# Transformer forward pass with windowed attention, MLP, FFN, pooling and convolution blocks

A Trainium2 kernel in raw Bass, and a series of changes to it. Each change is traced through the code, then its result is given.

The kernel carries 256 tokens of width 1024 through a chain of residual blocks held in `res`. Weight slabs arrive in a ring of five `raw` slots; the scalar engine makes the high part `w_hi`, the vector engine the low part `w_lo`, and the tensor engine multiplies them into the PSUM tensors `up_ps` and `acc`. Transposes go through the two banks of `tr_ps`, counted by `tr_ready` and `tr_read`. The attention block works on 16 items, four for each of four head pairs: `scores`, `logits`, `probs`, `normalise`, `turn_probs`, `copy_probs` and `attend` hand each item from engine to engine. In the MLP, qkv and FFN phases, `load_ada` and `ada` stream a second weight matrix through the two halves of `ada_raw`; order between engines, and between dependent instructions of the scalar or the vector engine, comes from counted semaphores.

## The inputs

The reference program's inputs, by name, type and shape:

~~~text
x: float32 [1, 256, 1024]
mix_norm_g: float32 [2, 1024]
mlp_norm_g: float32 [2, 1024]
final_norm_g: float32 [1024]
a_w_in: float32 [1, 1024, 2048]
a_ln_g: float32 [1, 1024]
a_ln_b: float32 [1, 1024]
a_w_s: float32 [1, 8, 128, 128]
a_b_s: float32 [1, 8, 128]
a_w_out: float32 [1, 1024, 1024]
b_w_qkv: float32 [1, 1024, 4608]
b_w_out: float32 [1, 512, 1024]
rel_bias: float32 [32, 24]
w_up: float32 [2, 1024, 4096]
w_down: float32 [2, 4096, 1024]
c_2: float32 [1, 1024]
ada_w_2: float32 [2, 1024, 9216]
ada_b_2: float32 [2, 9216]
norm_g_2: float32 [2, 3, 1024]
ffn_w_in_2: float32 [2, 2, 1024, 5632]
ffn_w_out_2: float32 [2, 2, 2816, 1024]
pool_w_2: float32 [1, 4, 256, 256]
pool_scale_2: float32 [1, 1024]
conv_w_in_2: float32 [1, 1024, 3072]
conv_w_2: float32 [1, 3, 1024]
conv_w_out_2: float32 [1, 1024, 1024]
final_g_2: float32 [1024]
~~~

## The kernel

This version passes the check below. Parts that the changes do not touch are left out, as marked.

~~~python
from contextlib import ExitStack
import math
import numpy as np
import concourse.bass as bass
from concourse import mybir
ALU = mybir.AluOpType
ACT = mybir.ActivationFunctionType
AX_X = mybir.AxisListType.X
F32 = mybir.dt.float32
F32R = mybir.dt.float32r
P = 128
D = 1024
KT = D // P
TOKENS = 256
TT = TOKENS // P
SLAB = 2048
UPK = 4
UPN = SLAB // UPK
DOWNK = SLAB // D
RING = 5
LEAD = 3
FILL = 4
NORM_FILLS = TT * KT // FILL
EPS = 1e-6
D_FF = 4 * D
D_FF_2 = ((8 * D // 3 + 255) // 256) * 256
HALF = UPN // 2
COLS = D // 2
MLP_CHUNKS = D_FF // UPN
FFN_CHUNKS = D_FF_2 // HALF
HEADS = 8
HD = 64
WINDOWS = ((128, 1), (512, 4), (2048, 16))
NG = len(WINDOWS)
PAIRS = HEADS // 2
ITEMS = 4 * PAIRS
GROUP_AT = ((0, 1, 2), (2, 0, 1))
N_BUCKETS = 32
VLEN = 3 * P
NEG_INF = -1e30
GROUPS = 8
ADA_COLS = 9 * D
ADA_UNITS = ADA_COLS // UPN
POOL_WINDOWS = (2, 4, 8, 16)
POOLS = len(POOL_WINDOWS)
CONV_W = 3
ROWS = {}
for _name, _n in (("mix", 2 * KT), ("mlp", 2 * KT), ("norm", 6 * KT), ("convw", CONV_W * KT), ("bs", GROUPS), ("c", KT)):
    ROWS[_name] = (sum(n for _, n in ROWS.values()), _n)
N_ROWS = sum(n for _, n in ROWS.values())
ADA_AT = {"mlp0": 0, "qkv": MLP_CHUNKS, "mlp1": MLP_CHUNKS + 2, "ffn0": ADA_UNITS, "ffn1": ADA_UNITS + FFN_CHUNKS - 2}
MODS = {"mlp1": (0,), "ffn0": (1, 2), "ffn1": (3,), "ffn2": (4, 5)}
MOD_FILLS = 2 * KT // FILL
GATES = {"ffn0": (0, 1), "ffn1": (2,), "ffn2": (3, 4), "ffn3": (5,)}
GATE_HALF = {sub: n for subs in GATES.values() for n, sub in enumerate(subs)}
FFN_AT = {"ffn0": 0, "ffn1": 1, "ffn2": 2, "ffn3": 3}
def attn_fill(i):
    p, r = divmod(i, 4)
    return 6 * p + (0, 1, 2, 4)[r]
# ... lines 60 to 82 left out
    def __init__(self, slab, up, tr, split, norm):
        self.slab, self.up, self.tr, self.split, self.norm = slab, up, tr, split, norm
def mid_fill(p, name, c):
    return p.tr + NORM_FILLS + TT * c + (MOD_FILLS * len(MODS.get(name, ())) if c else 0)
def plan():
    def fused(name, slabs, chunks):
        fills = NORM_FILLS + TT * chunks + MOD_FILLS * len(MODS.get(name, ()))
        return name, slabs * chunks, chunks, fills, TT * chunks, 1
# ... lines 91 to 116 left out
def build(nc, x, mix_norm_g, mlp_norm_g, final_norm_g, a_w_in, a_ln_g, a_ln_b, a_w_s, a_b_s, a_w_out,
# ... lines 118 to 121 left out
    N_SLABS = at["end"].slab
    ctx = ExitStack()
    with ctx:
        def sb(name, shape, dt=F32):
            return ctx.enter_context(nc.sbuf_tensor(name, shape, dt))
        def sem(name):
            return ctx.enter_context(nc.semaphore(name))
# ... lines 129 to 186 left out
        up_ps = ctx.enter_context(nc.psum_tensor("up_ps", [P, TT, UPN], F32))
        acc = ctx.enter_context(nc.psum_tensor("acc", [P, TT, D], F32))
        tr_ps = ctx.enter_context(nc.psum_tensor("tr_ps", [P, 2, 512], F32))
# ... lines 190 to 215 left out
        norm_ready, bank_shared = sem("norm_ready"), sem("bank_shared")
        pv_ready, o_hi, o_lo = sem("pv_ready"), sem("o_hi"), sem("o_lo")
        silu_done, ffn_mid = sem("silu_done"), sem("ffn_mid")
        mod_ready = sem("mod_ready")
# ... lines 220 to 225 left out
        NORM = {n: at[n].norm for n in ("gate_in", "mlp0", "qkv", "mlp1", "final1", "ffn0", "pool", "ffn1", "ffn2",
                                        "conv_in", "ffn3", "final2")}
        XN = {n: i for i, n in enumerate(n for n in NORM if n != "final1")}
        XT = {n: i for i, n in enumerate(n for n in XN if n not in ("pool", "final2"))}
        SUBS = ["ffn0", "pool", "ffn1", "ffn2", "conv_in", "ffn3"]
# ... lines 231 to 233 left out
        def up_src(w, s, col):
            return w[s * 512:(s + 1) * 512, bass.ds(col, UPN)].rearrange("(k p) n -> p k n", p=P)
        def load_bias(eng, h):
            e, b = h % 2, h // 2 % 2
            for j, n, count in (((0, 0, NG),), ((0, 2, 1), (1, 0, 2)))[e]:
                skew = bass.AP(tensor=bias_rows.tensor, offset=(h * NG + n) * VLEN, ap=[[1, P], [VLEN, count], [1, TOKENS]])
                eng.dma_start(bias_t[:, b, e, j:j + count], skew).then_inc(bias_landed[b], 16)
        def item(i):
            p, r = divmod(i, 4)
            return p, r // 2, r % 2
        def logits_of(t, e):
            src = xn[:, e, 0:NG * TOKENS] if t else mid[:, :, :].rearrange("p t n -> p (t n)")[:, e * NG * P:(e + 1) * NG * P]
            return src.rearrange("p (g n) -> p g n", g=NG)
        def probs_of(t, e):
            c0 = (0, 2 * NG * P)[t] + e * NG * P * (t + 1)
            return probs_n[:, c0:c0 + NG * P * (t + 1)]
        def turned_of(p, e, k):
            flat = ada_raw[:, p % 2, :]
            if k == 0:
                return flat[:, e * NG * TOKENS:(e + 1) * NG * TOKENS].rearrange("p (g n) -> p g n", g=NG)
            if e == 0:
                return flat[:, 2 * NG * TOKENS:2 * NG * TOKENS + NG * P].rearrange("p (g n) -> p g n", g=NG)
            return pre[:, p % 2, 0:NG * P].rearrange("p (g n) -> p g n", g=NG)
        @block.sync
        def _(sp):
            sp.dma_start(res[:, :, :], x.rearrange("b (t p) n -> p (b t) n", p=P)).then_inc(x_landed, 16)
# ... lines 260 to 281 left out
            def down_src(w, row):
                return w[bass.ds(row, DOWNK * P), :].rearrange("(k p) n -> p k n", p=P)
            def ffn_src(w, s, col):
                v = w[s * 512:(s + 1) * 512, :].rearrange("(k p) (h n) -> p k h n", p=P, h=2)
                return v[:, :, :, bass.ds(col, HALF)]
# ... lines 287 to 299 left out
            def mlp(name, layer):
                g = at[name].slab
                def up(g, j):
                    for s in range(2):
                        load(g + s, up_src(w_up[layer], s, j * UPN), up_view)
                def down(g, j):
                    for s in range(2):
                        load(g + s, down_src(w_down[layer], j * UPN + s * DOWNK * P), down_view)
                up(g, 0)
                for j in range(1, MLP_CHUNKS):
                    up(g + 4 * j - 2, j)
                    down(g + 4 * j, j - 1)
                down(g + 4 * MLP_CHUNKS - 2, MLP_CHUNKS - 1)
# ... lines 313 to 330 left out
            def gate_rows(layer):
                if layer:
                    sp.wait_ge(res_ready[1], 2 * NORM["ffn2"])
                for s in range(3):
                    sp.dma_start(gate_B[:, s, :], ada_b_2[layer:layer + 1, (3 * s + 2) * D:(3 * s + 3) * D]
                                 .to_broadcast([P, D])).then_inc(row_landed, 16)
# ... lines 337 to 375 left out
        def _(pool):
            nc.gpsimd.memset(flip[:, :, :], 0.0).then_inc(consts_ready, 1)
            nc.gpsimd.memset(ones[:, :], 1.0).then_inc(consts_ready, 1)
            nc.gpsimd.memset(neg_half[:, :], -0.5).then_inc(consts_ready, 1)
            pool.wait_ge(consts_ready, 3)
            nc.gpsimd.memset(rel[N_BUCKETS:N_BUCKETS + 1, :], 1.0).then_inc(consts_ready, 1)
# ... lines 382 to 389 left out
            def inverse_root(src, dst, ready):
                nc.gpsimd.tensor_tensor(dst, src, neg_half[:, 0:1], ALU.pow).then_inc(ready, 1)
            scaled = [0]
            def root_of(src, by, op, t, ready):
                nc.gpsimd.tensor_scalar(msq[:, t:t + 1], src, by, EPS, op, ALU.add).then_inc(msq_ready, 1)
                scaled[0] += 1
                pool.wait_ge(msq_ready, scaled[0])
                inverse_root(msq[:, t:t + 1], rstd[:, t:t + 1], ready)
            def norm(n, t):
                pool.wait_ge(sumsq_ready[t], 2 * n + 2)
                root_of(sumsq[:, t, 0:1], sumsq[:, t, 1:2], ALU.add, t, rstd_ready[t])
# ... lines 401 to 411 left out
        def _(act):
            def split_hi(n):
                if n < N_SLABS:
                    slot = n % RING
                    act.wait_ge(raw_landed[slot], 32 * (n // RING + 1))
                    nc.scalar.activation(w_hi[:, slot, :], raw[:, slot, :], ACT.Copy).then_inc(hi_ready, 1)
            def ahead(g):
                split_hi(g + LEAD)
            def hi_part(dst, tr):
                act.wait_ge(tr_ready, tr + 1)
                src = tr_ps[:, tr % 2, 0:dst.shape[1] * P].rearrange("p (f n) -> p f n", n=P)
                nc.scalar.activation(dst, src, ACT.Copy).then_inc(tr_hi, 1)
            def squares(n, t):
                for c in range(2):
# ... lines 426 to 447 left out
            def enter(name, gain_of, before=(), after=(), sub=None):
                norms = [NORM[name]] if name != "ffn0" else [NORM["final1"], NORM["ffn0"]]
                for g in before:
                    ahead(g)
                for n in norms:
                    squares(n, 0)
                if sub is not None:
                    act.wait_ge(mod_ready, sub + 1)
                if gain_of is not None:
                    norm_out(name, 0, gain_of)
                for n in norms:
                    squares(n, 1)
                if gain_of is not None:
                    norm_out(name, 1, gain_of)
                for g in after:
                    ahead(g)
            def vec(name, k):
                r0 = ROWS[name][0]
                return vecT[:, r0 + k:r0 + k + 1], None
            def load_ada(u, s):
                col = (u % ADA_UNITS) * UPN
                if u:
                    act.wait_ge(ada_step, 8 * u - 4 + 4 * s)
                act.dma_start(up_view(ada_raw[:, s, :]), up_src(ada_w_2[u // ADA_UNITS], s, col))\
                    .then_inc(ada_landed[s], 16)
# ... lines 473 to 500 left out
            def mlp(name):
                p = at[name]
                m0 = 0 if name == "mlp0" else MLP_CHUNKS
                unit0 = ADA_AT[name]
                def hidden(c, t, g):
                    if t == 0:
                        act.wait_ge(up0_ready, p.up + c + 1)
                    else:
                        act.wait_ge(slab_used, g + 2)
                    nc.scalar.activation(pre[:, t, :], up_ps[:, t, :], ACT.Relu).then_inc(relu_done, 1)
                    act.wait_ge(relu_done, 2 * (m0 + c) + t + 1)
                    nc.scalar.activation(mid[:, t, :], pre[:, t, :], ACT.Square).then_inc(mlp_mid, 1)
                def transposed(c):
                    for t in range(TT):
                        hi_part(hT_hi[:, :, t * P:(t + 1) * P], mid_fill(p, name, c) + t)
                def step(c, g):
                    load_ada(unit0 + c, 0)
                    ahead(g)
                    if c > 1:
                        load_ada(unit0 + c, 1)
                    for t in range(TT):
                        hidden(c, t, g)
                    if c == 1:
                        load_ada(unit0 + c, 1)
                    ahead(g + 1)
                    ahead(g + 2)
                    transposed(c)
                    ahead(g + 3)
                g = p.slab
                for s in range(2):
                    load_ada(unit0, s)
                hidden(0, 0, g)
                ahead(g)
                hidden(0, 1, g)
                ahead(g + 1)
                transposed(0)
                for c in range(1, MLP_CHUNKS):
                    step(c, g + 4 * c - 2)
            last = lambda name: at[name].slab - 1
            enter("mlp0", lambda k: vec("mlp", k), [last("mlp0") - 1], [last("mlp0")])
            mlp("mlp0")
            enter("qkv", lambda k: vec("mix", KT + k), [last("qkv") - 1], [last("qkv")])
            p = at["qkv"]
            stage = [mid, pre, xn]
            for c in range(6):
                g = p.slab + 2 * c
                ahead(g)
                for t in range(TT):
                    if t == 0:
                        act.wait_ge(up0_ready, p.up + c + 1)
                    else:
                        act.wait_ge(slab_used, g + 2)
                    nc.scalar.activation(stage[c % 3][:, t, 0:UPN], up_ps[:, t, :], ACT.Copy).then_inc(qkv_copied, 1)
                ahead(g + 1)
            for b in range(3):
                g = p.slab + 12 + 2 * b
                if b < 2:
                    load_ada(ADA_AT["qkv"] + b, 0)
                ahead(g)
                for t in range(TT):
                    if t == 0:
                        act.wait_ge(up0_ready, p.up + 6 + b + 1)
                    else:
                        act.wait_ge(slab_used, g + 2)
                    act.wait_ge(bias_stored, 16)
                    nc.scalar.activation(v_tok[:, t, b * UPN:(b + 1) * UPN], up_ps[:, t, :], ACT.Copy)\
                        .then_inc(qkv_copied, 1)
                if b < 2:
                    load_ada(ADA_AT["qkv"] + b, 1)
                    ahead(g + 1)
            p = at["attn"]
            def probs(i):
                pair, t, e = item(i)
                act.wait_ge(logit_ready, i + 1)
                pt = logits_of(t, e)[:, :, 0:P * (t + 1)]
                nc.scalar.activation(pt, pt, ACT.Exp, bias=nmx[:, i:i + 1], scale=-1.0, accum_out=den[:, i:i + 1])\
                    .then_inc(prob_ready, 1)
            def copy_probs(i):
                pair, t, e = item(i)
                if (t, e) == (0, 0) and pair >= 2:
                    act.wait_ge(pv_ready, pair - 1)
                for k in range(t + 1):
                    tr = p.tr + attn_fill(i) + k
                    act.wait_ge(tr_ready, tr + 1)
                    dst = turned_of(pair, e, k)
                    if k == 0:
                        dst = dst[:, :, t * P:(t + 1) * P]
                    nc.scalar.activation(dst, tr_ps[:, tr % 2, 0:NG * P].rearrange("p (g n) -> p g n", g=NG), ACT.Copy)\
                        .then_inc(tr_read, 1)
            def out_hi(pair):
                act.wait_ge(pv_ready, pair + 1)
                nc.scalar.activation(hT_hi[:, pair, :], up_ps[:, 1, 0:TOKENS], ACT.Copy).then_inc(o_hi, 1)
            act.wait_ge(ada_step, 8 * (ADA_AT["qkv"] + 2))
            for i in range(ITEMS):
                probs(i)
                if i >= 2:
                    copy_probs(i - 2)
                if i > 4 and i % 4 == 3:
                    out_hi(i // 4 - 1)
                if i == ITEMS - 4:
                    ahead(at["attn"].slab - 1)
            copy_probs(ITEMS - 2)
            copy_probs(ITEMS - 1)
            out_hi(PAIRS - 1)
            enter("mlp1", lambda k: vec("mlp", KT + k), [last("mlp1") - 1], [last("mlp1")])
            mlp("mlp1")
            def affine(sub):
                s = sub % 3
                return lambda k: (gain[:, s, k:k + 1], mod[:, s, k:k + 1])
            def ffn(name):
                p = at[name]
                unit0 = ADA_AT.get(name)
                def gates(c, t, g):
                    if t == 0:
                        act.wait_ge(up0_ready, p.up + c + 1)
                    else:
                        act.wait_ge(slab_used, g + 2)
                    nc.scalar.activation(pre[:, t, 0:HALF], up_ps[:, t, 0:HALF], ACT.Silu).then_inc(silu_done, 1)
                def transposed(c, f0=0):
                    for t in range(TT):
                        hi_part(hT_hi[:, f0:f0 + 2, t * P:(t + 1) * P], mid_fill(p, name, c) + t)
                def step(c, g):
                    if unit0 is not None and c >= 2:
                        load_ada(unit0 + c - 2, 0)
                    ahead(g)
                    if unit0 is not None and c >= 2:
                        load_ada(unit0 + c - 2, 1)
                    for t in range(TT):
                        gates(c, t, g)
# ... lines 630 to 664 left out
            for c in range(6):
# ... lines 666 to 675 left out
                if c == 4:
                    for k in range(KT):
                        act.wait_ge(tr_ready, at["conv_out"].tr + k + 1)
                        nc.scalar.activation(uT[:, k, CONV_W - 1:], tr_ps[:, (at["conv_out"].tr + k) % 2, 0:TOKENS],
                                             ACT.Copy).then_inc(tr_read, 1)
                if c < 5:
                    ahead(g + 1)
                g += 2
            for k in range(0, KT, 2):
                act.wait_ge(tr_read, at["conv_out"].tr + KT + k + 2)
                nc.scalar.activation(xT_hi[:, k:k + 2, :], conv[:, k:k + 2, :], ACT.Copy).then_inc(conv_hi, 1)
            for k in range(-1, 2):
                ahead(g + k)
# ... lines 689 to 692 left out
        def _(dve):
            steps = [0]
            def own(ins):
                ins.then_inc(dve_step, 1)
                steps[0] += 1
                dve.wait_ge(dve_step, steps[0])
            def split_lo(n):
                if n < N_SLABS:
                    slot = n % RING
                    dve.wait_ge(hi_ready, n + 1)
                    nc.vector.tensor_tensor(w_lo[:, slot, :], raw[:, slot, :], w_hi[:, slot, :].bitcast(F32),
                                            ALU.subtract).then_inc(lo_ready, 1)
            def ahead(g):
                split_lo(g + LEAD)
            def lo_part(hi, lo, tr, h):
                dve.wait_ge(tr_hi, h + 1)
                src = tr_ps[:, tr % 2, 0:lo.shape[1] * P].rearrange("p (f n) -> p f n", n=P)
                nc.vector.tensor_tensor(lo, src, hi.bitcast(F32), ALU.subtract).then_inc(tr_read, 1)
            def scale_tokens(n, t):
                dve.wait_ge(rstd_ready[t], n + 1)
                for c in range(2):
                    cols = slice(c * COLS, (c + 1) * COLS)
                    nc.vector.tensor_scalar(xn[:, t, cols], res[:, t, cols], rstd[:, t:t + 1], None, ALU.mult)\
                        .then_inc(xn_ready, 1)
            def norm_split(name, t, ks=range(0, KT, 2)):
                for k in ks:
# ... lines 719 to 725 left out
                    own(nc.vector.tensor_copy(hi, src))
                    nc.vector.tensor_tensor(lo, src, hi.bitcast(F32), ALU.subtract).then_inc(xT_ready, 1)
            def enter(name, products, before=(), after=(), last_norm=None):
                for c in range(2):
                    products(0, c)
                for g in before:
                    ahead(g)
                if last_norm is not None:
                    last_norm(0)
                    for c in range(2):
                        products(1, c)
                scale_tokens(NORM[name], 0)
                if last_norm is None:
                    products(1, 0)
                if name in XT:
                    norm_split(name, 0, (0, 2))
                if last_norm is None:
                    products(1, 1)
                else:
                    last_norm(1)
                if name in XT:
                    norm_split(name, 0, (4, 6))
                scale_tokens(NORM[name], 1)
                if name in XT:
                    norm_split(name, 1)
                for g in after:
                    ahead(g)
            def ada(u, s):
                col = (u % ADA_UNITS) * UPN
                dst = ada_acc[:, col:col + UPN]
                dve.wait_ge(ada_landed[s], 16 * (u + 1))
                for q in range(UPK):
                    k = s * UPK + q
                    src = ada_raw[:, s, q * UPN:(q + 1) * UPN]
                    if k == 0:
                        a = nc.vector.tensor_scalar(dst, src, cond[:, k:k + 1], None, ALU.mult)
                    else:
                        dve.wait_ge(ada_step, 8 * u + k)
                        a = nc.vector.scalar_tensor_tensor(out=dst, in0=src, scalar=cond[:, k:k + 1], in1=dst,
                                                           op0=ALU.mult, op1=ALU.add)
                    a.then_inc(ada_step, 1)
# ... lines 767 to 782 left out
            def residual(g, product, gate=None, sub=None):
                def products(t, c):
                    if sub is not None and (t, c) == (0, 0):
                        dve.wait_ge(gate_ready, sub + 1)
                    if (t, c) == (TT - 1, 1):
                        dve.wait_ge(slab_used, g + 1)
                    else:
                        dve.wait_ge(acc_ready, 3 * product + 2 * t + c + 1)
                    cols = slice(c * COLS, (c + 1) * COLS)
                    src = acc[:, t, cols]
                    if gate is not None:
                        own(nc.vector.scalar_tensor_tensor(out=xn[:, t, cols], in0=src, scalar=gate,
                                                           in1=gate_B[:, sub % 3, cols], op0=ALU.mult, op1=ALU.mult))
                        src = xn[:, t, cols]
                    nc.vector.tensor_tensor(res[:, t, cols], res[:, t, cols], src, ALU.add).then_inc(res_ready[t], 1)
                return products
# ... lines 799 to 858 left out
            def mlp(name):
                p = at[name]
                unit0 = ADA_AT[name]
                h0 = p.split
                def transposed(c):
                    for t in range(TT):
                        tiles = (slice(None), slice(None), slice(t * P, (t + 1) * P))
                        lo_part(hT_hi[tiles], hT_lo[tiles], mid_fill(p, name, c) + t, h0 + 2 * c + t)
                g = p.slab
                ahead(g)
                ada(unit0, 0)
                ahead(g + 1)
                transposed(0)
                ada(unit0, 1)
                def step(c, g):
                    for s in range(2):
                        ahead(g + s)
                        if (c, s) == (1, 0):
                            for sub in MODS.get(name, ()):
                                modulation(name, sub)
                        ada(unit0 + c, s)
                    ahead(g + 2)
                    transposed(c)
                    ahead(g + 3)
                for c in range(1, MLP_CHUNKS):
                    step(c, g + 4 * c - 2)
            enter("mlp0", residual(last("mlp0"), 0), [last("mlp0") - 1], [last("mlp0")])
            mlp("mlp0")
            enter("qkv", residual(last("qkv"), 1), [last("qkv") - 1], [last("qkv")])
            p = at["qkv"]
            tr0 = p.tr + NORM_FILLS
            for c in range(6):
                g = p.slab + 2 * c
                ahead(g)
                for n in ((), (c - 1,), (c - 1, c))[c % 3]:
                    for t in range(TT):
                        tr = tr0 + TT * n + t
                        dve.wait_ge(tr_ready, tr + 1)
                        nc.vector.tensor_copy(qkT[:, 4 * n:4 * n + 4, t * P:(t + 1) * P],
                                              tr_ps[:, tr % 2, :].rearrange("p (f n) -> p f n", n=P))\
                            .then_inc(tr_read, 1)
                ahead(g + 1)
            for b in range(3):
                g = p.slab + 12 + 2 * b
                ahead(g)
                if b < 2:
                    ada(ADA_AT["qkv"] + b, 0)
                    ahead(g + 1)
                    ada(ADA_AT["qkv"] + b, 1)
            def logits(i):
                pair, t, e = item(i)
                nk = P * (t + 1)
                if e == 0:
                    dve.wait_ge(score_ready, i // 2 + 1)
                if (t, e) == (0, 0):
                    dve.wait_ge(bias_landed[pair % 2], 48 * (pair // 2 + 1))
                if t:
                    src = acc[:, :, :].rearrange("p t n -> p (t n)")[:, e * NG * TOKENS:(e + 1) * NG * TOKENS]
                else:
                    src = (up_ps[:, 0, 0:NG * P], acc[:, 1, COLS:COLS + NG * P])[e]
                nc.vector.tensor_tensor_reduce(
                    out=logits_of(t, e)[:, :, 0:nk], in0=src.rearrange("p (g n) -> p g n", g=NG),
                    in1=bias_t[:, pair % 2, e, :, TOKENS - nk:TOKENS], scale=-HD ** -0.5, scalar=-NEG_INF, op0=ALU.add,
                    op1=ALU.min, accum_out=nmx[:, i:i + 1]).then_inc(logit_ready, 1)
            def normalise(i):
                pair, t, e = item(i)
                dve.wait_ge(prob_ready, i + 1)
                own(nc.vector.reciprocal(rden[:, i:i + 1], den[:, i:i + 1]))
                if i >= 4:
                    dve.wait_ge(tr_ready, at["attn"].tr + attn_fill(i - 4) + t + 1)
                src = logits_of(t, e)[:, :, 0:P * (t + 1)]
                nc.vector.tensor_scalar(probs_of(t, e).rearrange("p (g n) -> p g n", g=NG), src, rden[:, i:i + 1], None,
                                        ALU.mult).then_inc(norm_ready, 1)
            def out_lo(pair):
                dve.wait_ge(o_hi, pair + 1)
                nc.vector.tensor_tensor(hT_lo[:, pair, :], up_ps[:, 1, 0:TOKENS], hT_hi[:, pair, :].bitcast(F32), ALU.subtract)\
                    .then_inc(o_lo, 1)
            logits(0)
            logits(1)
            for i in range(ITEMS):
                if i + 2 < ITEMS:
                    logits(i + 2)
                normalise(i)
                if i > 4 and i % 4 == 3:
                    out_lo(i // 4 - 1)
            ahead(at["attn"].slab - 1)
            out_lo(PAIRS - 1)
            enter("mlp1", residual(last("mlp1"), 2), [last("mlp1") - 1], [last("mlp1")])
            mlp("mlp1")
            def final(name, dst, t, ready):
                dve.wait_ge(rstd_ready[t], NORM[name] + 1)
                for c in range(2):
                    cols = slice(c * COLS, (c + 1) * COLS)
                    nc.vector.scalar_tensor_tensor(out=dst[:, t, cols], in0=res[:, t, cols], scalar=rstd[:, t:t + 1],
                                                   in1=gF[:, cols], op0=ALU.mult, op1=ALU.mult).then_inc(ready, 1)
            def gate(sub):
                s = sub % 3
                half = GATE_HALF[sub]
                dve.wait_ge(gate_ps_ready, sub + 1)
# ... lines 958 to 964 left out
            def ffn(name, sub, carried=None):
                p = at[name]
                f0 = FFN_AT[name] * FFN_CHUNKS
                unit0 = ADA_AT.get(name)
                h0 = p.split
                def gated_mid(c, t):
                    dve.wait_ge(silu_done, 2 * (f0 + c) + t + 1)
                    nc.vector.tensor_tensor(mid[:, t, 0:HALF], pre[:, t, 0:HALF], up_ps[:, t, HALF:UPN],
                                            ALU.mult).then_inc(ffn_mid, 1)
                def transposed(c, f=0):
                    for t in range(TT):
                        tiles = (slice(None), slice(f, f + 2), slice(t * P, (t + 1) * P))
                        lo_part(hT_hi[tiles], hT_lo[tiles], mid_fill(p, name, c) + t, h0 + 2 * c + t)
# ... lines 978 to 1011 left out
                def rest():
                    if unit0 is not None:
                        ada(unit0 + FFN_CHUNKS - 3, 1)
                return rest
            def block_norm(t):
                dve.wait_ge(gF_landed, 16)
                final("final1", res, t, res_ready[t])
# ... lines 1019 to 1074 left out
            def conv_split(k):
                dve.wait_ge(conv_hi, k // 2 + 1)
                nc.vector.tensor_tensor(xT_lo[:, k:k + 2, :], conv[:, k:k + 2, :], xT_hi[:, k:k + 2, :].bitcast(F32),
                                        ALU.subtract).then_inc(conv_lo, 1)
            for k in range(KT):
                tr = q.tr + KT + k
# ... lines 1081 to 1098 left out
        def _(pe):
            def mm(dst, a, b, start=False, stop=False):
                return nc.tensor.matmul(dst, a, b, start=start, stop=stop, skip_group_check=True)
            def up_tile(g, s, t, qs=range(UPK), x0=None):
# ... lines 1103 to 1144 left out
            def down_slab(g, hi, lo, k0, start, ready=None):
                pe.wait_ge(lo_ready, g + 1)
                for t in range(TT):
                    if ready is not None:
                        pe.wait_ge(tr_read, ready[0] + (t + 1) * ready[1])
                    last = down_tile(g, t, hi, lo, k0, start)
                last.then_inc(slab_used, 1)
            def down_last(g, hi, lo, k0, start, ready=None, between=None, pairs=False):
                for t in range(TT):
                    if ready is not None:
                        pe.wait_ge(tr_read, ready[0] + (t + 1) * ready[1])
                    if t == 0:
                        pe.wait_ge(lo_ready, g + 1)
                        if pairs:
                            pe.wait_ge(o_lo, PAIRS // 2)
                    last = down_tile(g, t, hi, lo, k0, start)
                    if t == 1:
                        last.then_inc(slab_used, 1)
                    else:
                        pe.wait_ge(lo_ready, g + 2)
                        if pairs:
                            pe.wait_ge(o_lo, PAIRS)
                    last = down_halves(g + 1, t, hi, lo, k0 + 2, between if t else None)
                last.then_inc(slab_used, 1)
            def bank(tr):
                if tr >= 2:
                    pe.wait_ge(tr_read, tr - 1)
                return tr_ps[:, tr % 2, :]
            def turn(src, t, f0, n, tr, order=ident):
                dst = bank(tr)
                for q in range(n):
                    tile = src[:, t, (f0 + q) * P:(f0 + q + 1) * P]
                    last = nc.tensor.transpose(dst[:, q * P:(q + 1) * P], tile, order)
                last.then_inc(tr_ready, 1)
            def turn_tokens(src, f, tr):
                dst = bank(tr)
                for t in range(TT):
                    last = nc.tensor.transpose(dst[:, t * P:(t + 1) * P], src[:, t, f * P:(f + 1) * P], ident)
                last.then_inc(tr_ready, 1)
            def turn_norm(name, t):
                for b in range(KT // FILL):
                    pe.wait_ge(xn_ready, 4 * XN[name] + 2 * t + b + 1)
                    if (t, b) == (0, 0):
                        pe.wait_ge(tr_read, at[name].tr)
                    turn(xn, t, b * FILL, FILL, at[name].tr + (KT // FILL) * t + b)
            def first_chunk(name, turned=True):
                g = at[name].slab
                x0 = TT * KT // 2 * XT[name]
# ... lines 1193 to 1204 left out
            for n, src in ((0, rows), (1, rows_b[:, 0, :]), (2, rows_b[:, 1, :])):
                if n >= 2:
                    pe.wait_ge(tr_read, n - 1)
                w = src.shape[0]
                nc.tensor.transpose(tr_ps[:, n % 2, 0:w], src, ident[0:w, 0:w]).then_inc(tr_ready, 1)
            g = at["gate_in"].slab
            first_chunk("gate_in", turned=False)
            for c in range(1, 4):
                up_chunk(g + 2 * c, free=(gelu_done, 2 * (c - 1) + 1))
                if c == 1:
# ... lines 1215 to 1217 left out
                    for q in range(GROUPS):
                        nc.tensor.transpose(bank(p.tr + q)[:, 0:P], ws_raw[:, q, :], ident).then_inc(tr_ready, 1)
                    pe.wait_ge(mask_landed, 32)
                    for n in range(NG):
# ... lines 1222 to 1243 left out
            def modulation(name, sub, half):
                fill = mid_fill(at[name], name, 0) + TT + MOD_FILLS * MODS[name].index(sub)
                pe.wait_ge(ada_step, 8 * ((sub // 3) * ADA_UNITS + 6 * (sub % 3) + 4))
                for q in range(half * MOD_FILLS // 2, (half + 1) * MOD_FILLS // 2):
# ... lines 1248 to 1251 left out
                    last.then_inc(tr_ready, 1)
            def mlp(name, after, early=True):
                p = at[name]
                m0 = 0 if name == "mlp0" else MLP_CHUNKS
                g = p.slab
                def turn_mid(c, t):
                    pe.wait_ge(mlp_mid, 2 * (m0 + c) + t + 1)
                    turn(mid, t, 0, 4, mid_fill(p, name, c) + t)
                def between(s, t):
                    if (s, t) == (0, 0):
                        for t in range(TT):
                            turn_mid(0, t)
                    elif s == 1:
                        for sub in MODS.get(name, ()):
                            modulation(name, sub, t)
                first_chunk(name)
                for c in range(1, MLP_CHUNKS - 1):
                    gb = g + 4 * c - 2
                    up_chunk(gb, (relu_done, 2 * (m0 + c - 1) + 1), between if c == 1 else None)
                    for s in range(2):
                        down_slab(gb + 2 + s, hT_hi, hT_lo, 2 * s, c == 1 and s == 0,
                                  (mid_fill(p, name, c - 1), 1))
                    for t in range(TT):
                        turn_mid(c, t)
                c = MLP_CHUNKS - 1
                gb = g + 4 * c - 2
                up_chunk(gb, (relu_done, 2 * (m0 + c - 1) + 1))
                down_slab(gb + 2, hT_hi, hT_lo, 0, False, (mid_fill(p, name, c - 1), 1))
                pe.wait_ge(lo_ready, gb + 4)
                down_tile(gb + 3, 0, hT_hi, hT_lo, 2, False)
                turn_mid(c, 0)
                down_tile(gb + 3, 1, hT_hi, hT_lo, 2, False).then_inc(slab_used, 1)
                turn_mid(c, 1)
                down_last(gb + 4, hT_hi, hT_lo, 0, False, (mid_fill(p, name, c), 1),
                          (lambda: turn_norm(after, 0)) if early else None)
                if not early:
                    turn_norm(after, 0)
            mlp("mlp0", "qkv")
            p = at["qkv"]
            stage = [mid, pre, xn]
            tr0 = p.tr + NORM_FILLS
            def qk_turn(n, i):
                pe.wait_ge(qkv_copied, 2 * n + 2 + 6 * i)
                for t in range(TT):
                    turn(stage[n], t, 0, 4, tr0 + TT * (n + 3 * i) + t, flip[:, i, :])
            for i in range(2):
                for b in range(3):
                    c = 3 * i + b
                    if c == 0:
                        first_chunk("qkv")
                    else:
                        up_chunk(p.slab + 2 * c, free=(qkv_copied, 2 * (c - 1) + 1))
                    if b:
                        qk_turn(b - 1, i)
                qk_turn(2, i)
            for b in range(3):
                up_chunk(p.slab + 12 + 2 * b, free=(qkv_copied, 2 * (6 + b - 1) + 1))
            p = at["attn"]
            pe.wait_ge(tr_read, p.tr)
            pe.wait_ge(qkv_copied, 18)
            def scores(s):
                pair, t = divmod(s, 2)
                if s >= 2:
                    pe.wait_ge(logit_ready, 2 * s - 2)
                nk = P * (t + 1)
                for j in range(NG):
                    for e in range(2):
                        rows_h = slice(e * HD, (e + 1) * HD)
                        n = GROUP_AT[e][j]
                        if t:
                            dst = acc[:, :, :].rearrange("p t n -> p (t n)")[:, (e * NG + j) * nk:(e * NG + j + 1) * nk]
                        else:
                            dst = (up_ps[:, 0, j * nk:(j + 1) * nk], acc[:, 1, COLS + j * nk:COLS + (j + 1) * nk])[e]
                        if (t, j, e) == (1, 2, 0):
                            pe.wait_ge(bank_shared, pair + 1)
                        last = mm(dst, qkT[rows_h, 4 * n + pair, t * P:(t + 1) * P], qkT[rows_h, 12 + 4 * n + pair, 0:nk],
                                  start=True, stop=True)
                        if (t, j, e) == (1, 0, 1):
                            last.then_inc(bank_shared, 1)
                last.then_inc(score_ready, 1)
            def turn_probs(i):
                pair, t, e = item(i)
                pe.wait_ge(norm_ready, i + 1)
                src = probs_of(t, e).rearrange("p (g k n) -> p g k n", g=NG, n=P)
                for k in range(t + 1):
                    tr = p.tr + attn_fill(i) + k
                    dst = bank(tr)
                    for j in range(NG):
                        last = nc.tensor.transpose(dst[:, j * P:(j + 1) * P], src[:, j, k, :], flip[:, 0, :])
                    last.then_inc(tr_ready, 1)
            def attend(pair):
                pe.wait_ge(tr_read, p.tr + 6 * (pair + 1))
                if pair:
                    pe.wait_ge(o_lo, pair)
                for j in range(NG):
                    for k in range(TT):
                        for e in range(2):
                            n = GROUP_AT[e][j]
                            c0 = n * UPN + (2 * pair + e) * HD
                            last = mm(up_ps[e * HD:(e + 1) * HD, 1, k * P:TOKENS], v_tok[:, k, c0:c0 + HD],
                                      turned_of(pair, e, k)[:, j, :], start=(j == 0 and k == 0), stop=(j == NG - 1 and k == 1))
                last.then_inc(pv_ready, 1)
            scores(0)
            scores(1)
            for i in range(ITEMS):
                turn_probs(i)
                if i % 2 and i // 2 + 2 < 2 * PAIRS:
                    scores(i // 2 + 2)
                if i > 4 and i % 4 == 2:
                    attend(i // 4 - 1)
            attend(PAIRS - 1)
            p = at["attn_out"]
            down_last(p.slab, hT_hi, hT_lo, 0, True, between=lambda: turn_norm("mlp1", 0), pairs=True)
            mlp("mlp1", "ffn0", False)
            def gate(sub):
                s = sub % 3
                pe.wait_ge(ada_step, 8 * ((sub // 3) * ADA_UNITS + 6 * s + 6))
                for c in range(2):
                    n = (3 * s + 2) * D + c * 512
                    last = mm(acc[:, GATE_HALF[sub], c * 512:(c + 1) * 512], ones[:, :], ada_acc[:, n:n + 512],
                              start=True, stop=True)
                last.then_inc(gate_ps_ready, 1)
            def ffn(name, after):
# ... lines 1375 to 1378 left out
                def turn_mid(c, t):
                    pe.wait_ge(ffn_mid, 2 * (f0 + c) + t + 1)
                    turn(mid, t, 0, 2, mid_fill(p, name, c) + t)
                def between(s, t):
                    if (s, t) == (0, 0):
# ... lines 1384 to 1414 left out
                down_halves(gb + 3, 0, hT_hi, hT_lo, 2)
                down_tile(gb + 2, 1, hT_hi, hT_lo, 0, False).then_inc(slab_used, 1)
                pe.wait_ge(tr_read, ready + 4)
                down_halves(gb + 3, 1, hT_hi, hT_lo, 2,
# ... lines 1419 to 1478 left out
_INS = ["x", "mix_norm_g", "mlp_norm_g", "final_norm_g", "a_w_in", "a_ln_g", "a_ln_b", "a_w_s", "a_b_s", "a_w_out",
        "b_w_qkv", "b_w_out", "rel_bias", "w_up", "w_down", "c_2", "ada_w_2", "ada_b_2", "norm_g_2", "ffn_w_in_2",
        "ffn_w_out_2", "pool_w_2", "pool_scale_2", "conv_w_in_2", "conv_w_2", "conv_w_out_2", "final_g_2"]
def kernel(**inputs):
# ... lines 1483 to 1486 left out
    for name in _INS:
        a = np.ascontiguousarray(inputs[name])
        arrays[f"in_{name}"] = a
        args.append(nc.dram_tensor(f"in_{name}", a.shape, mybir.dt.from_np(a.dtype), kind="ExternalInput").ap())
    masks = nc.inline_tensor(bucket_masks(), "bucket_masks").ap()
    bias_rows = nc.dram_tensor("bias_rows", (HEADS * NG * VLEN,), F32).ap()
    out = nc.dram_tensor("out", (1, TOKENS, D), F32, kind="ExternalOutput").ap()
# ... lines 1494 to 1498 left out
~~~

## The check

Each version is built for the chip and then run in the instruction-level simulator with its race detector on. The run must end, and the outputs must be finite and agree with the reference within bounds. A version can fail by a data race (a PSUM bank conflict among them), a semaphore race, a deadlock, NaN or inf, wrong values, a read of memory that it has not written, or a refusal by the build. The simulator fills memory that was never written with NaN and refuses most reads of bytes that still belong to an earlier tile.

## Change 1, to the kernel above

~~~diff
--- before.py
+++ after.py
@@ -244,6 +244,9 @@
         def logits_of(t, e):
             src = xn[:, e, 0:NG * TOKENS] if t else mid[:, :, :].rearrange("p t n -> p (t n)")[:, e * NG * P:(e + 1) * NG * P]
             return src.rearrange("p (g n) -> p g n", g=NG)
+        def heads_of():
+            whole = up_ps[:, 1, 0:TOKENS]
+            return bass.AP(tensor=whole.tensor, offset=whole.offset + P - 1, ap=[list(whole.ap[0]), [P, TT], [-1, P]])
         def probs_of(t, e):
             c0 = (0, 2 * NG * P)[t] + e * NG * P * (t + 1)
             return probs_n[:, c0:c0 + NG * P * (t + 1)]
@@ -589,7 +592,7 @@
                         .then_inc(tr_read, 1)
             def out_hi(pair):
                 act.wait_ge(pv_ready, pair + 1)
-                nc.scalar.activation(hT_hi[:, pair, :], up_ps[:, 1, 0:TOKENS], ACT.Copy).then_inc(o_hi, 1)
+                nc.scalar.activation(hT_hi[:, pair, :].rearrange("p (t n) -> p t n", t=TT), heads_of(), ACT.Copy).then_inc(o_hi, 1)
             act.wait_ge(ada_step, 8 * (ADA_AT["qkv"] + 2))
             for i in range(ITEMS):
                 probs(i)
@@ -931,7 +934,8 @@
                                         ALU.mult).then_inc(norm_ready, 1)
             def out_lo(pair):
                 dve.wait_ge(o_hi, pair + 1)
-                nc.vector.tensor_tensor(hT_lo[:, pair, :], up_ps[:, 1, 0:TOKENS], hT_hi[:, pair, :].bitcast(F32), ALU.subtract)\
+                nc.vector.tensor_tensor(hT_lo[:, pair, :].rearrange("p (t n) -> p t n", t=TT), heads_of(),
+                                        hT_hi[:, pair, :].bitcast(F32).rearrange("p (t n) -> p t n", t=TT), ALU.subtract)\
                     .then_inc(o_lo, 1)
             logits(0)
             logits(1)
@@ -1174,7 +1178,10 @@
                 dst = bank(tr)
                 for q in range(n):
                     tile = src[:, t, (f0 + q) * P:(f0 + q + 1) * P]
-                    last = nc.tensor.transpose(dst[:, q * P:(q + 1) * P], tile, order)
+                    if order is ident:
+                        last = nc.tensor.transpose(dst[:, q * P:(q + 1) * P], tile, ident)
+                    else:
+                        last = mm(dst[:, q * P:(q + 1) * P], tile, order, start=True, stop=True)
                 last.then_inc(tr_ready, 1)
             def turn_tokens(src, f, tr):
                 dst = bank(tr)
@@ -1337,7 +1344,7 @@
                     tr = p.tr + attn_fill(i) + k
                     dst = bank(tr)
                     for j in range(NG):
-                        last = nc.tensor.transpose(dst[:, j * P:(j + 1) * P], src[:, j, k, :], flip[:, 0, :])
+                        last = nc.tensor.transpose(dst[:, j * P:(j + 1) * P], src[:, j, k, :], ident)
                     last.then_inc(tr_ready, 1)
             def attend(pair):
                 pe.wait_ge(tr_read, p.tr + 6 * (pair + 1))
~~~

The probability transposes in `turn_probs` use `ident` instead of `flip[:, 0, :]`, `out_hi` and `out_lo` read `up_ps` through a hand-built view `heads_of()`, and `turn` issues `mm` for orders other than `ident`. Two things are to be checked: whether `heads_of()` restores token order within each 128-column block of `up_ps[:, 1, 0:TOKENS]`, and whether `mm` fills each `tr_ps` tile with the values `nc.tensor.transpose` gave.

`load_bias` reads `bias_rows` with step 1 along both partition and column, so row p, column c of `bias_t` is entry p + c. This is a function of query minus key if queries run backwards down the partitions and keys forwards, which is the order that `flip[:, 0, :]` gives the queries. With `ident`, `turn_probs` leaves row r at column r, so after `attend` column 128t + r of `up_ps[:, 1, 0:TOKENS]` is token 128t + 127 - r. Element (t, n) of `heads_of()` is column 128t + 127 - n, hence token 128t + n. `out_hi` and `out_lo` both read it, and key rows still match `v_tok`.

`flip[:, i, :]` is a fresh slice, so queries and keys both take `mm`, which computes `tile.T @ order`. The Trainium skill ("TensorE: Matmul & The Clock Gate") gives a transpose as the same product. Four products fill 512 columns, one bank. `start=True` clears written-bits, not data, and each column block receives one product, so no block disturbs another. `last` still raises `tr_ready`.

Verdict: it passes the check.

Result: the version passed the check.

## Change 2, on top of change 1

~~~diff
--- before.py
+++ after.py
@@ -1178,10 +1178,7 @@
                 dst = bank(tr)
                 for q in range(n):
                     tile = src[:, t, (f0 + q) * P:(f0 + q + 1) * P]
-                    if order is ident:
-                        last = nc.tensor.transpose(dst[:, q * P:(q + 1) * P], tile, ident)
-                    else:
-                        last = mm(dst[:, q * P:(q + 1) * P], tile, order, start=True, stop=True)
+                    last = nc.tensor.transpose(dst[:, q * P:(q + 1) * P], tile, order)
                 last.then_inc(tr_ready, 1)
             def turn_tokens(src, f, tr):
                 dst = bank(tr)
@@ -1300,7 +1297,7 @@
             def qk_turn(n, i):
                 pe.wait_ge(qkv_copied, 2 * n + 2 + 6 * i)
                 for t in range(TT):
-                    turn(stage[n], t, 0, 4, tr0 + TT * (n + 3 * i) + t, flip[:, i, :])
+                    turn(stage[n], t, 0, 4, tr0 + TT * (n + 3 * i) + t, order=ident if i else flip[:, 0, :])
             for i in range(2):
                 for b in range(3):
                     c = 3 * i + b
~~~

`turn` goes back to one `nc.tensor.transpose` call for every order, and `qk_turn` passes `ident` for the keys while keeping `flip[:, 0, :]` for the queries. Two things are to be checked: whether `ident` puts the keys into `qkT` in the order that `bias_t` and `v_tok` assume, and whether `nc.tensor.transpose` with `flip[:, 0, :]` gives the query order that `heads_of()` undoes.

The vector engine copies fill `tr0 + TT * n + t` to `qkT[:, 4 * n:4 * n + 4, t * P:(t + 1) * P]`, so keys (i = 1) occupy slots 12 to 23. With `ident` the tile is plainly transposed, and key 128t + j lands in column 128t + j. `bias_t` holds entry p + c at row p, column c. With query 127 - p of a tile on row p, both the t = 0 slice (columns 128 to 255) and the t = 1 slice give entry 255 - (query - key), provided keys ascend. `v_tok` is copied from `up_ps` without turning, so its rows ascend too, and `attend` contracts key j with row j. Ascending keys are what both need.

For queries, `nc.tensor.transpose(dst[:, q * P:(q + 1) * P], tile, order)` with `flip[:, 0, :]` is the call of the kernel above, and computes `tile.T @ order`: column j receives token 127 - j. `turn_probs` with `ident` keeps that order into `up_ps`. `heads_of()` reads column 128t + 127 - n for token 128t + n. One reversal meets one undoing, so tokens come out in order.

Verdict: it passes the check.

Result: the version passed the check.

## Change 3, to the kernel above

~~~diff
--- before.py
+++ after.py
@@ -244,6 +244,9 @@
         def logits_of(t, e):
             src = xn[:, e, 0:NG * TOKENS] if t else mid[:, :, :].rearrange("p t n -> p (t n)")[:, e * NG * P:(e + 1) * NG * P]
             return src.rearrange("p (g n) -> p g n", g=NG)
+        def heads_of():
+            whole = up_ps[:, 1, 0:TOKENS]
+            return bass.AP(tensor=whole.tensor, offset=whole.offset + P - 1, ap=[list(whole.ap[0]), [P, TT], [-1, P]])
         def probs_of(t, e):
             c0 = (0, 2 * NG * P)[t] + e * NG * P * (t + 1)
             return probs_n[:, c0:c0 + NG * P * (t + 1)]
@@ -1337,7 +1340,7 @@
                     tr = p.tr + attn_fill(i) + k
                     dst = bank(tr)
                     for j in range(NG):
-                        last = nc.tensor.transpose(dst[:, j * P:(j + 1) * P], src[:, j, k, :], flip[:, 0, :])
+                        last = nc.tensor.transpose(dst[:, j * P:(j + 1) * P], src[:, j, k, :], ident)
                     last.then_inc(tr_ready, 1)
             def attend(pair):
                 pe.wait_ge(tr_read, p.tr + 6 * (pair + 1))
~~~

`turn_probs` transposes the probabilities with `ident` instead of `flip[:, 0, :]`, and a helper `heads_of()` is defined beside `logits_of`. Two things are to be checked: whether `up_ps[:, 1, 0:TOKENS]` holds the tokens in the order in which `out_hi` and `out_lo` read it, and whether the key rows of `turned_of` line up with the rows of `v_tok` in `attend`.

`load_bias` gives row p, column c of `bias_t` the entry p + c, so with keys ascending the bias depends on query minus key when row p of a tile holds query 127 - p. `qk_turn` produces this with `flip[:, 0, :]`, and probabilities therefore leave `normalise` with query rows reversed. Transposed with `ident`, row r becomes column r, and `copy_probs` stores it in that order. `attend` then leaves token 128t + 127 - r in column 128t + r of `up_ps[:, 1, 0:TOKENS]`. `out_hi` and `out_lo` still read `up_ps[:, 1, 0:TOKENS]` straight through, and no line calls `heads_of()`. Column 0 of `hT_hi` thus carries token 127, and column 128 token 255.

For the keys, `ident` and `flip[:, 0, :]` differ only in the columns of the product; row j of the turned tile is key j either way. `v_tok` rows are in token order, so `attend` sums correctly.

The fault lies in the query order alone. The output projection takes `hT_hi` and `hT_lo` columns as tokens, and `residual` adds to each token the attention result of its mirror within the 128-token block, which gives wrong values.

Verdict: it gives wrong values.

Result: the version gave wrong values.

~~~text
output 0 (1, 256, 1024): relative error 2.313e-01 (under 2e-2 is asked for); farthest at (0, 1, 47): -3.131777286529541 for 0.6170081496238708
~~~

## Change 4, to the kernel above

~~~diff
--- before.py
+++ after.py
@@ -544,6 +544,8 @@
             stage = [mid, pre, xn]
             for c in range(6):
                 g = p.slab + 2 * c
+                for u, s in (((0, 0), (0, 1)), (), ((1, 0),), ((1, 1),), (), ())[c]:
+                    load_ada(ADA_AT["qkv"] + u, s)
                 ahead(g)
                 for t in range(TT):
                     if t == 0:
@@ -554,9 +556,9 @@
                 ahead(g + 1)
             for b in range(3):
                 g = p.slab + 12 + 2 * b
-                if b < 2:
-                    load_ada(ADA_AT["qkv"] + b, 0)
                 ahead(g)
+                if b == 2:
+                    nc.scalar.activation(den[:, 0:1], neg_half[:, 0:1], ACT.Exp)
                 for t in range(TT):
                     if t == 0:
                         act.wait_ge(up0_ready, p.up + 6 + b + 1)
@@ -566,7 +568,6 @@
                     nc.scalar.activation(v_tok[:, t, b * UPN:(b + 1) * UPN], up_ps[:, t, :], ACT.Copy)\
                         .then_inc(qkv_copied, 1)
                 if b < 2:
-                    load_ada(ADA_AT["qkv"] + b, 1)
                     ahead(g + 1)
             p = at["attn"]
             def probs(i):
@@ -595,11 +596,12 @@
                 probs(i)
                 if i >= 2:
                     copy_probs(i - 2)
-                if i > 4 and i % 4 == 3:
-                    out_hi(i // 4 - 1)
+                if i >= 8 and i % 4 == 0:
+                    out_hi(i // 4 - 2)
                 if i == ITEMS - 4:
                     ahead(at["attn"].slab - 1)
             copy_probs(ITEMS - 2)
+            out_hi(PAIRS - 2)
             copy_probs(ITEMS - 1)
             out_hi(PAIRS - 1)
             enter("mlp1", lambda k: vec("mlp", KT + k), [last("mlp1") - 1], [last("mlp1")])
@@ -898,13 +900,13 @@
                                               tr_ps[:, tr % 2, :].rearrange("p (f n) -> p f n", n=P))\
                             .then_inc(tr_read, 1)
                 ahead(g + 1)
+                if 1 <= c <= 4:
+                    ada(ADA_AT["qkv"] + (c - 1) // 2, (c - 1) % 2)
             for b in range(3):
                 g = p.slab + 12 + 2 * b
                 ahead(g)
                 if b < 2:
-                    ada(ADA_AT["qkv"] + b, 0)
                     ahead(g + 1)
-                    ada(ADA_AT["qkv"] + b, 1)
             def logits(i):
                 pair, t, e = item(i)
                 nk = P * (t + 1)
@@ -939,10 +941,11 @@
                 if i + 2 < ITEMS:
                     logits(i + 2)
                 normalise(i)
-                if i > 4 and i % 4 == 3:
-                    out_lo(i // 4 - 1)
+                if i >= 8 and i % 4 == 1:
+                    out_lo(i // 4 - 2)
             ahead(at["attn"].slab - 1)
-            out_lo(PAIRS - 1)
+            for pair in range(PAIRS - 2, PAIRS):
+                out_lo(pair)
             enter("mlp1", residual(last("mlp1"), 2), [last("mlp1") - 1], [last("mlp1")])
             mlp("mlp1")
             def final(name, dst, t, ready):
@@ -1351,12 +1354,12 @@
                             last = mm(up_ps[e * HD:(e + 1) * HD, 1, k * P:TOKENS], v_tok[:, k, c0:c0 + HD],
                                       turned_of(pair, e, k)[:, j, :], start=(j == 0 and k == 0), stop=(j == NG - 1 and k == 1))
                 last.then_inc(pv_ready, 1)
-            scores(0)
-            scores(1)
+            for s in range(3):
+                scores(s)
             for i in range(ITEMS):
                 turn_probs(i)
-                if i % 2 and i // 2 + 2 < 2 * PAIRS:
-                    scores(i // 2 + 2)
+                if i % 2 and i // 2 + 3 < 2 * PAIRS:
+                    scores(i // 2 + 3)
                 if i > 4 and i % 4 == 2:
                     attend(i // 4 - 1)
             attend(PAIRS - 1)
~~~

The `load_ada` and `ada` calls of the qkv phase move to its first six chunks, a one-column `Exp` is added, `out_hi` and `out_lo` run later, and `scores` runs one step further ahead. Two things are to be checked: whether the waits among `attend`, `out_hi` and `out_lo` all complete with each pair handled once, and whether each `load_ada` refills `ada_raw` only after `ada` has read it.

`attend` runs for pairs 0, 1, 2 after `turn_probs` 6, 10, 14, and for 3 at the end. `out_hi` takes pairs 0 and 1 at steps 8 and 12, then 2 and 3 after the loop; `out_lo` takes them at steps 9 and 13, then 2 and 3. Each pair occurs once. `attend(1)` needs `o_lo` at 1, from step 9; `attend(2)` needs 2, from step 13. `out_hi(2)` follows `copy_probs(14)`, which frees the banks for `turn_probs(15)`; `attend(3)` needs `out_lo(2)` and `copy_probs(15)`, neither of which needs it. No circle forms. `scores` at step i needs `logit_ready` at i + 3, met before `normalise(i)`.

`load_ada` of units 8 and 9 waits for `ada_step` at 60, 64, 68 and 72, the ends of `ada(7, 0)`, `ada(7, 1)`, `ada(8, 0)` and `ada(8, 1)`. The last two loads stand at chunks 2 and 3, and the `ada` calls they await end chunks 1 and 2, needing no scalar work of a later chunk. Four calls bring `ada_step` to 80, the value awaited before `copy_probs` reuses `ada_raw`. The `Exp` into `den[:, 0:1]` is issued before the last two `v_tok` copies, whose `qkv_copied` counts the tensor engine awaits before `scores`, so `probs(0)` writes `den` after it.

Verdict: it passes the check.

Result: the version passed the check.

## Change 5, on top of change 4

~~~diff
--- before.py
+++ after.py
@@ -556,9 +556,9 @@
                 ahead(g + 1)
             for b in range(3):
                 g = p.slab + 12 + 2 * b
+                if b < 2:
+                    load_ada(ADA_AT["qkv"] + b, 0)
                 ahead(g)
-                if b == 2:
-                    nc.scalar.activation(den[:, 0:1], neg_half[:, 0:1], ACT.Exp)
                 for t in range(TT):
                     if t == 0:
                         act.wait_ge(up0_ready, p.up + 6 + b + 1)
~~~

The one-column `Exp` into `den` is removed, and a `load_ada` call for half 0 is added to the first two chunks of the scalar engine's last qkv loop. Two things are to be checked: whether every transfer into `ada_raw[:, 0, :]` has landed before `copy_probs` writes there through `turned_of`, and whether `ada_landed[0]` reaching `16 * (u + 1)` means that unit `u` has landed.

Half 0 of `ada_raw` receives eight transfers in `mlp("mlp0")`, then unit 8 at c = 0 and unit 9 at c = 2, which brings `ada_landed[0]` to 160. The added calls repeat unit 8 at b = 0 and unit 9 at b = 1, raising it to 176 and 192. They wait for `ada_step` at 60 and 68, but the scalar engine already waited for 72 at c = 3, so both pass at once. No `ada` call consumes the b = 0 transfer, and no line between waits for 176.

The two transfers therefore write the same bytes of `ada_raw[:, 0, :]` with no order. The Trainium skill ("DMA: Bandwidth & Descriptors") says that sharing a queue does not order two DMAs' writes; only the completion semaphore does. The b = 1 transfer races with the b = 0 transfer, before `copy_probs` is reached.

`copy_probs` is no better protected: it follows `ada_step` at 80, which covers neither transfer. The count fails too, since `ada(10, 0)` in `mlp("mlp1")` waits for 176, which the repeats supply before unit 10 lands. Both faults come later in the program.

Verdict: it fails with a data race.

Result: the version failed with a data race.

~~~text
RaceCondition: Single-core race (core 0)
WRITE(ada_raw) without proper synchronization with prior op WRITE(ada_raw) that updates ada_landed0 to 176, but this WRITE only waited on ada_landed0 >= 160. Both are SDMA packets (numbered per (queue, engine) ring, over the whole run, in the order their producers registered them): prior is packets on HWDGE queue of Activation (qActDynamicHW) engines 0,1,2,3,4,5,6,7,8,9,10,11,12,13,14,15 (#20 on engine 0); current is packets on HWDGE queue of Activation (qActDynamicHW) engines 0,1,2,3,4,5,6,7,8,9,10,11,12,13,14,15 (#21 on engine 0): same ring (engine 0), but no packet from #20 up to (not inclu [cut]
[cut]
~~~
